# A change to a kernel

A Trainium2 kernel in raw Bass. Each change is traced through the code before it is run; then its result is given, and at the end why.

## The inputs

From the reference program:

~~~python
D_MODEL = 1024
BATCH = 1
SEQ = 256
DEPTH = 4
N_MIXERS = 3
BLOCK = 128
N_BUCKETS = 32
MAX_DISTANCE = 128
N_BIAS_CH = 16
DA_HEADS = 8
DA_QK_DIM = 64
DA_V_DIM = 2 * DA_QK_DIM
SB_HEADS = 16
SB_DIM = D_MODEL // SB_HEADS
SW_Q_HEADS = 16
SW_KV_HEADS = 4
SW_DIM = 64
SW_WINDOW = 128
D_FF = 2752
CONV_W = 3
EPS = 1e-6
NEG = -1e30
N_A = (DEPTH + 2) // 3
N_B = (DEPTH + 1) // 3
N_C = DEPTH // 3
DEPTH_2 = 1
D_MIX = D_MODEL
N_ATTN_HEADS = 8
ATTN_HEAD_DIM = 64
D_ATTN = N_ATTN_HEADS * ATTN_HEAD_DIM
D_POOL = D_MIX - D_ATTN
POOL_WINDOWS = (2, 4, 8, 16)
N_POOL_GROUPS = len(POOL_WINDOWS)
POOL_GROUP_DIM = D_POOL // N_POOL_GROUPS
D_IN = 3 * D_ATTN + D_POOL
MOBA_BLOCK = 256
MOBA_TOPK = 3
Q_CHUNK = 32
N_MEM = 256
XA_HEADS = 4
XA_HEAD_DIM = D_MODEL // XA_HEADS
D_FF_2 = 2816
MACARON_WEIGHT = 0.5
RMS_EPS = 1e-6
_drawn_inputs = setup_inputs
def setup_inputs(seed=0):
    out = dict(first_inputs(seed))
    for name, value in second_inputs(seed + 1).items():
        if name != "x":
            out[name + "_2"] = value
    return out
def setup_inputs(seed=0):
    import zlib
    import numpy as np
    out = dict(_drawn_inputs(seed))
    spreads = {}
    factors = {'sw_sinks': 4.658}
    for name, (base, spread) in spreads.items():
        noise = np.random.default_rng([zlib.crc32(name.encode()), seed]).standard_normal(out[name].shape)
        drawn = base * np.exp(spread * noise) if base else spread * noise
        out[name] = __import__('jax').numpy.asarray(drawn.astype(out[name].dtype))
    for name, factor in factors.items():
        out[name] = (out[name] * factor).astype(out[name].dtype)
    return out
~~~

## The kernel

This version passes the check below. Parts that the changes do not touch are left out, as marked.

~~~python
import math
from contextlib import ExitStack
import numpy as np
import concourse.bass as bass
from concourse import mybir
P = 128
T = 256
D = 1024
KC = D // P
QB = T // P
BW = 256
BE = KC * BW
RING = 3
DEPTH = 4
F1, F2 = 2752, 2816
NSTEP = 11
NLOOP, LSTEPS = 2, 4
PE_NLOOP, PE_LSTEPS = 3, 2
NCH = 2 * NSTEP
HD = 64
N_BUCKETS, MAX_DIST = 32, 128
NEG = -1e30
EPS = 1e-6
TW = 384
MACARON = 0.5
ROOT_HD = 8.0
# ... lines 27 to 29 left out
G_ATTN, G_FFN, G_FINAL = 0, 4, 8
(G_FFN1_PRE, G_FFN1_POST, G_MIX_PRE, G_MIX_POST, G_XA_PRE, G_MEM, G_XA_POST, G_FFN2_PRE,
 G_FFN2_POST) = range(9, 18)
G_POOL, G_SUBLN, NG = 18, 19, 21
AT = {
    "diff": dict(scores=(5, 6, 9, 10, 17, 18, 21, 22), turn=(8, 9, 12, 13, 20, 21, 24, 25),
                 values=(11, 12, 13, 14, 23, 24, 25, 26), back=(13, 14, 15, 16, 25, 26, 27, 28)),
    "stick": dict(scores=(5, 6, 9, 10, 17, 18, 21, 22), parts=(7, 8, 11, 12, 19, 20, 23, 24), suffix=(8, 9, 12, 13, 20, 21, 24, 25),
                  values=(11, 12, 14, 15, 24, 25, 26, 27)),
    "slide": dict(scores=(5, 6, 8, 9, 10, 11, 12, 13), turn=(8, 9, 11, 12, 13, 14, 15, 16),
                  values=(9, 10, 12, 14, 14, 15, 16, 17)),
# ... lines 41 to 46 stand in the diff
    c = dict(n=0, u=0, f=0, stat=0, sqs=0, scaled=0, tree=0, x=4, hd=0, sg=0, rg=0, tk=0, us=0, mix=0, fill=[0, 0])
    out = []
    def stat(ph):
        ph.update(stat=c["stat"], tree=c["tree"])
        c["stat"] += 1
        c["tree"] += 1
        return ph
    def prep(gain):
        ph = stat(dict(kind="prep", gain=gain, act=0, fill=c["fill"][0], sqs=c["sqs"], x=c["x"], r=0))
# ... lines 56 to 60 left out
        ph = stat(dict(kind="bridge", blocks=blocks, src=src, gain=gain, weight=weight, n=c["n"], u=c["u"],
                       sqs=c["sqs"], x=c["x"], bank=4 + (c["u"] + len(blocks)) % 4, before=out[-1],
                       r_turned=r_turned, mem_turned=out[-1].get("mem")))
# ... lines 64 to 73 left out
    def mix(form, blocks, wo, stat, groups=8, rows=(0, 1, 2, 3), **kw):
# ... lines 75 to 86 left out
        ph = dict(kind="ffn", bias_used=c["sg"], index=c["hd"] // NSTEP, F=F, act=0, fill=c["fill"][0] - 1, n=c["n"],
                  u=c["u"], f=c["f"], hd=c["hd"], up=wup, down=wdown, conv=conv, dst=dst, stat=stat, x=c["x"], wide=conv is None, us=c["us"])
# ... lines 89 to 125 left out
        scale=256 ** -0.5)
# ... lines 127 to 130 left out
    for before, ph in zip(out, out[1:]):
# ... lines 132 to 134 left out
def model_kernel(nc, io, out):
    phases, total = plan()
# ... lines 137 to 142 left out
    tree_of = {ph["stat"]: ph["tree"] for ph in phases if ph["kind"] == "prep"}
    with ExitStack() as ctx:
        def sb(name, shape, dt=F32):
            return ctx.enter_context(nc.sbuf_tensor("sb_" + name, shape, dt))
        def sem(name):
            return ctx.enter_context(nc.semaphore(name))
        raw = sb("raw", [P, RING, BE])
        w_hi = sb("w_hi", [P, RING, BE], F32R)
        w_lo = sb("w_lo", [P, RING, BE], F32R)
        x = sb("x", [P, KC, T])
        a_hl = [sb(f"a_hl{i}", [P, 2, KC, T], F32R) for i in range(2)]
        a_hi, a_lo = [t[:, 0, :, :] for t in a_hl], [t[:, 1, :, :] for t in a_hl]
# ... lines 155 to 160 left out
        cw = sb("cw", [P, NCH * 32])
        gains = sb("gains", [P, KC, NG])
        ident = sb("ident", [P, P])
        ones = sb("ones", [P, P])
# ... lines 165 to 172 left out
        lam_s = sb("lam_s", [P, 4])
        lam_fac = sb("lam_fac", [P, 2, 4])
        sink = sb("sink", [P, 16])
# ... lines 176 to 199 left out
        first_rows = kT[0:DEPTH, 4:8, :].rearrange("p c t -> p (c t)")
        x_rows = work[:, 4096:6144].rearrange("p (b d) -> p b d", b=QB)
# ... lines 202 to 207 left out
        rel_rows = y[0:N_BUCKETS, 0, 0:16]
        bucket_rows = y[0:N_BUCKETS, 2:4, :].rearrange("p a b -> p (a b)")[:, 0:TW]
        pin = y[:, 0:4, :]
        win_a = y[:, 4:8, :]
        inv_cnt = bias[:, 8:12, :]
        table_sb = y[0:16, 4:6, :].rearrange("p a b -> p (a b)")[:, 0:TW]
        PS = ctx.enter_context(nc.psum_tensor("ps", [P, 8, 512], F32))
        DB = [PS[:, i, :] for i in range(4)]
# ... lines 216 to 222 stand in the diff
        s_rows = sem("s_rows")
        s_misc = sem("s_misc")
        s_tab_in = sem("s_tab_in")
        s_mem_in = sem("s_mem_in")
# ... lines 227 to 229 left out
        first_hi = sem("first_hi")
        first_lo = sem("first_lo")
        x_first = sem("x_first")
        y_first = sem("y_first")
        s_setup_pe = sem("s_setup_pe")
        s_gain = sem("s_gain")
        s_conv = sem("s_conv")
        s_tab = sem("s_tab")
# ... lines 238 to 242 left out
        s_lam = sem("s_lam")
        s_memT = sem("s_memT")
        raw_ready = [sem(f"raw_ready{i}") for i in range(RING)]
        hi_ready = sem("hi_ready")
        lo_ready = sem("lo_ready")
# ... lines 248 to 253 left out
        x_ready = sem("x_ready")
        act_hi = [sem(f"act_hi{i}") for i in range(2)]
        act_lo = [sem(f"act_lo{i}") for i in range(2)]
        sq_ready = sem("sq_ready")
# ... lines 258 to 318 left out
        def both(ap, n=2):
# ... lines 320 to 385 left out
        def _(sp):
            def load(a, s, dst, src):
                if a >= RING:
                    wait_block(sp, a - RING, s)
                sp.dma_start(dst, src).then_inc(raw_ready[a % RING], 16)
            def slot(a, k):
                return raw[:, a % RING, :].rearrange("p (k n) -> p k n", k=k)
            def small_loads():
                sp.wait_ge(s_rows, 2)
                sp.dma_start(conv_rows[0:24, 0:F1], io["ffn_conv_w"].rearrange("l w (h f) -> (l w h) f", h=2))\
                    .then_inc(s_cin, 16)
                sp.dma_start(conv_rows[24:32, 0:F1], io["ffn_conv_b"].rearrange("l (h f) -> (l h) f", h=2))\
                    .then_inc(s_cin, 16)
                sp.dma_start(lam[:, :, :, :].rearrange("p a b c -> p (a b c)"),
# ... lines 400 to 406 stand in the diff
                        src = io[w][l][:, c0:c0 + BW].rearrange("(k p) n -> p k n", p=P)
                        load(ph["n"] + i, 0, slot(ph["n"] + i, KC), src)
                elif ph["kind"] == "mix":
                    for i, (_, (w, l), c0, _) in enumerate(ph["blocks"]):
                        if ph["n"] + i == RING:
                            small_loads()
# ... lines 413 to 418 stand in the diff
                        if ph["n"] + i == RING + 2:
                            sp.dma_start(poolw[:, :, :], io["pool_w_2"][0].rearrange("g c d -> c g d")).then_inc(s_poolw, 16)
                    for i in range(4):
# ... lines 422 to 424 left out
                        src = io[w][l][row * BW:(row + 1) * BW, :]
                        load(b, 0, slot(b, 2), src.rearrange("(k p) n -> p k n", p=P))
                elif ph["kind"] == "ffn":
                    if ph["dst"] == "tok":
                        sp.wait_ge(s_memT, 4)
                        sp.dma_start(gain_row, io["ffn2_post_g_2"].to_broadcast([P, D])).then_inc(s_gain_row, 16)
                    def up(s0, s, ph=ph):
                        for part in range(2):
                            w, l, c0 = ph["up"][part]
                            b = up_block(ph, s0, part)
                            if packed(ph, s0):
# ... lines 436 to 438 left out
                                wait_block(sp, b - RING)
                                sp.dma_start(slot(b, KC)[:, :, n:2 * n], halves[1]).then_inc(s_half_in, 16)
                                sp.wait_ge(s_half_in, 16 * (2 * ph["index"] + part + 1))
# ... lines 442 to 445 left out
                        if s0 == NSTEP - 1 and "mem" in ph:
                            sp.wait_ge(act_lo[1], 8 * ph["mem"]["fill"])
                            sp.dma_start(x_rows, io["mem_2"][0].rearrange("(b p) d -> p b d", p=P)).then_inc(s_mem_in, 16)
# ... lines 449 to 458 left out
            for q in range(QB):
                for e in range(2):
                    sp.wait_ge(s_outc, 2 * q + e + 1)
                    sp.dma_start(out[0][q * P:(q + 1) * P, e * 512:(e + 1) * 512], v[:, q, e * 512:(e + 1) * 512])\
                        .then_inc(s_out, 16)
            sp.wait_ge(s_out, 64)
# ... lines 465 to 484 left out
        def _(pool):
            links = [0]
            def link(ins):
                links[0] += 1
                ins.then_inc(pool_link, 1)
                pool.wait_ge(pool_link, links[0])
# ... lines 491 to 575 left out
        def mix_act(act, ph, split, root):
# ... lines 577 to 626 left out
            def exps(g):
                sg = ph["sg"] + g
                small, e = sm_small[:, g % 2], sub_small[:, g % 4]
                if form == "cross":
                    act.wait_ge(negmax, g + 1)
                    for q in range(QB):
                        ins = act.activation(prob_x[:, g, q, :], PS[:, 4 + g % 2, q * T:(q + 1) * T], ACT.Exp,
                                             scale=ph["scale"], bias=small[:, 1, q:q + 1],
# ... lines 635 to 651 left out
            def copy_turned(g):
# ... lines 653 to 656 left out
                act.activation(combT[:, g % 2, :], PS[:, 6, 0:3 * P], ACT.Copy).then_inc(pt_ready, 1)
            def scale_values(g):
# ... lines 659 to 670 left out
                act.activation(e[:, 3, :], e[:, 2, :], ACT.Exp, scale=-0.5).then_inc(sub_step, 1)
# ... lines 672 to 674 left out
                for q in range(QB):
                    ins = act.activation(otok[:, g % 2, q, :], PS[:, 7, q * P:(q + 1) * P], ACT.Copy,
                                         scale=e[:, 3, q:q + 1])
                ins.then_inc(otok_ready, 1)
            def out_hi(g):
                act.wait_ge(back_done, 8 * ph["diff"] + g + 1)
                act.activation(a_hi[a][:, g, :], PS[:, back_bank(g), 0:T], ACT.Copy, scale=sub).then_inc(act_hi[a], 1)
            if form == "stick":
                act.wait_ge(s_const, 3)
                act.activation(upper_r[:, :], upper[:, :], ACT.Copy).then_inc(s_exact, 1)
                act.activation(ones_r[:, :], ones[:, :], ACT.Copy).then_inc(s_exact, 1)
            for h in range(2 * (N + 4)):
# ... lines 687 to 699 left out
                else:
                    if h in at.get("pool", ()):
                        pool_hi(at["pool"].index(h))
                    for g in range(ph["groups"]):
                        if at["values"][g] == h:
# ... lines 705 to 717 stand in the diff
                    split(b + 3)
                if form == "stick" and h in at["suffix"]:
                    weights_of(at["suffix"].index(h))
                if h in at["scores"]:
                    (soft_plus if form == "stick" else exps)(at["scores"].index(h))
        @block.scalar
        def _(act):
            act.dma_start(first_rows, io["attn_norm"]).then_inc(s_first, 16)
            act.dma_start(rel_rows, io["rel_bias"]).then_inc(s_tab_in, 16)
            act.dma_start(bucket_rows, io["bucket_of_distance"]).then_inc(s_tab_in, 16)
            def split(a, s=0):
                if a >= NBLOCKS:
                    return
                act.wait_ge(raw_ready[a % RING], 16 * (a // RING + 1) + 16 * s)
                if a >= RING:
                    act.wait_ge(blocks_done, a - RING + 1 + RING * s)
                act.activation(w_hi[:, a % RING, :], raw[:, a % RING, :], ACT.Copy).then_inc(hi_ready, 1)
            def root(si, r=0, bank=3, mul=1.0, loaded=False):
# ... lines 736 to 740 left out
                act.activation(sd[:, :], PS[:, bank, 0:T], ACT.Ln, scale=mul / D, bias=eps_ap(mul)).then_inc(sd_ready, 1)
                act.wait_ge(sd_ready, si + 1)
                act.activation(r_all[:, r, :], sd[:, :], ACT.Exp, scale=-0.5).then_inc(r_ready, 1)
            def square_pair(src, i):
                act.activation(sq[:, 2 * i:2 * i + 2, :], src, ACT.Square).then_inc(sq_ready, 1)
# ... lines 746 to 767 left out
            def prep_hi(ph, i, by_chunk=False):
                for c in (2 * i, 2 * i + 1):
                    if by_chunk and c == 0:
                        act.wait_ge(x_first, 1)
                    else:
                        act.wait_ge(x_ready, ph["x"] - 4 + i + 1)
                    act.activation(a_hi[0][:, c, :], x[:, c, :], ACT.Copy,
                                   scale=gains[:, c, ph["gain"]:ph["gain"] + 1]).then_inc(act_hi[0], 1)
            def mem_hi():
                for i in range(4):
                    act.wait_ge(s_memT, i + 1)
                    for c in (2 * i, 2 * i + 1):
                        act.activation(a_hi[1][:, c, :], UB[i][:, (c % 2) * T:(c % 2 + 1) * T], ACT.Copy,
                                       scale=gains[:, c, G_MEM:G_MEM + 1]).then_inc(act_hi[1], 1)
                    act.activation(sq_mem[:, 2 * i:2 * i + 2, :], UB[i].rearrange("p (c t) -> p c t", c=2), ACT.Square)\
                        .then_inc(sq_mem_ready, 1)
# ... lines 784 to 805 stand in the diff
                    exp_and_ln(act)
                    for i in range(4):
                        if ph["src"] == "y":
                            y_bank_wait(act, ph, i)
                            square_pair(DB[i].rearrange("p (c t) -> p c t", c=2), i)
                        else:
                            act.wait_ge(x_ready, ph["x"] - 4 + i + 1)
                            square_pair(x[:, 2 * i:2 * i + 2, :], i)
                    if ph["blocks"]:
                        split(ph["n"] + 2)
                    root(ph["stat"], 0, ph["bank"], (ph["weight"] or 1.0) ** -2, loaded=True)
# ... lines 817 to 833 left out
                elif kind == "ffn":
                    def up(s0, s, ph=ph):
# ... lines 836 to 842 left out
                        def newest_tap(c):
# ... lines 844 to 854 left out
                            for h in range(2):
                                at = (2 * s0 + c) * 32
                                rw, rb = (ph["conv"] * 3 + 2) * 2 + h, 24 + ph["conv"] * 2 + h
                                act.activation(acc[ps, c, h, :], us[ps, c, h, :], ACT.Identity,
                                               scale=cw[ps, bass.ds(at + rw + 64 * s, 1)],
# ... lines 860 to 909 left out
        def _(pe):
# ... lines 911 to 917 left out
            def square_total(si, tree, bank=3, squares=sq):
                pe.wait_ge(sq_sum, tree + 1)
                if si >= 1 and squares is sq:
                    pe.wait_ge(sd_ready, si)
                pe.matmul(PS[:, bank, 0:T], ones[:, :], squares[:, 0, :], start=True, stop=True, skip_group_check=True)\
                    .then_inc(ss_done, 1)
            def square_total_of_four(ph):
                pe.wait_ge(sd_ready, ph["stat"])
                for c in (0, 1, 6, 7):
                    if c == 0:
                        pe.wait_ge(sq_sum, ph["tree"] + 1)
                    if c == 6:
                        pe.wait_ge(sq_ready, 4 * ph["sqs"] + 4)
                    ins = pe.matmul(PS[:, ph["bank"], 0:T], ones[:, :], sq[:, c, :], start=c == 0, stop=c == KC - 1,
                                    skip_group_check=True)
                ins.then_inc(ss_done, 1)
            def turn_root(r, si, o):
                pe.wait_ge(r_ready, si + 1)
                pe.wait_ge(sd_ready, si + 1)
                for q in range(QB):
                    ins = pe.matmul(o[:, q:q + 1], r_all[0:1, r, q * P:(q + 1) * P], ones[0:1, 0:1], start=True, stop=True,
                                    skip_group_check=True)
                ins.then_inc(rT_done, 1)
            def mem_product(typ, b, o, j, k):
                wh, wl = weights(b, KC)
                js, first, last = slice(j * P, (j + 1) * P), (j, k) == (0, 0), k == KC - 1
                if typ == "mv":
                    return product(o, a_hi[1][:, k, js], a_lo[1][:, k, js], wh[:, k, :], wl[:, k, :], first, last)
                return product(o, wh[:, k, js], wl[:, k, js], a_hi[1][:, k, :], a_lo[1][:, k, :], first, last)
# ... lines 947 to 953 stand in the diff
                for i, (typ, _, _, _) in enumerate(ph["blocks"]):
                    b, u = ph["n"] + i, ph["u"] + i
                    wait_block(pe, b)
                    pe.wait_ge(u_free, u - 3)
                    if ph["mem_turned"] and i == 0:
                        pe.wait_ge(act_hi[1], 8 * ph["mem_turned"]["fill"] + 8)
                        pe.wait_ge(act_lo[1], 8 * ph["mem_turned"]["fill"] + 8)
                        pe.wait_ge(sq_mem_ready, 4)
                    for j in range(2):
                        for k in range(KC):
                            ins = mem_product(typ, b, UB[u % 4][:, j * T:(j + 1) * T], j, k)
# ... lines 965 to 970 left out
            def mix(ph):
                ah, al, a = a_hi[0], a_lo[0], ph["to"]
                N, form, at = len(ph["blocks"]), ph["form"], AT[ph["form"]]
                def project(i, order):
                    typ = ph["blocks"][i][0]
                    wh, wl = weights(ph["n"] + i, KC)
                    for j, k in order:
                        if i == 0 and j == 0:
                            if ph["n"] == 0 and k in (0, 2):
                                pe.wait_ge(first_lo, k // 2 + 1)
                            if ph["n"] == 0 and k == KC // 2:
                                wait_block(pe, 0)
                            pe.wait_ge(act_hi[ph["act"]], 8 * ph["fill"] + k + 1)
                            pe.wait_ge(act_lo[ph["act"]], 8 * ph["fill"] + k + 1)
# ... lines 985 to 1125 left out
                def stick_scores(g):
# ... lines 1127 to 1129 left out
                    for s in range(2):
                        ps, o = slice(s * HD, (s + 1) * HD), PS[:, 4 + s, :]
                        pe.matmul(o[:, 0:T], kT[ps, g, 0:P], qT[ps, g, :], start=True, stop=True, skip_group_check=True)
                        ins = pe.matmul(o[:, T:3 * P], kT[ps, g, P:T], qT[ps, g, P:T], start=True, stop=True,
                                        skip_group_check=True)
                    ins.then_inc(z_done, 1)
                def suffix(g):
# ... lines 1137 to 1142 left out
                    for e, t in enumerate(t_parts(g)):
                        pe.matmul(near, upper_r[:, :], t[:, :, 0:T], start=e == 0, stop=False, skip_group_check=True)
                        pe.matmul(near[:, :, P:T], ones_r[:, :], t[:, :, T:3 * P], start=False, stop=e == 1,
                                  skip_group_check=True)
                        ins = pe.matmul(far, upper_r[:, :], t[:, :, T:3 * P], start=e == 0, stop=e == 1,
                                        skip_group_check=True)
                    ins.then_inc(cs_done, 1)
                def stick_values(g):
                    bank = value_bank("stick", g)
# ... lines 1152 to 1156 left out
                    if before:
                        pe.wait_ge(act_lo[a], 8 * ph["out_fill"] + before[-1] + 1)
                    for s in range(2):
                        z, es = zbuf[:, 2 * (g % 4) + s, :], slice((2 * g + s) * HD, (2 * g + s + 1) * HD)
# ... lines 1161 to 1171 left out
                def values(g):
# ... lines 1173 to 1176 left out
                    pT, es = combT[:, g % 2, :], slice(g * P, (g + 1) * P)
                    pe.matmul(PS[:, 7, 0:P], pT[:, 0:P], v[:, 0, es], start=True, stop=True, skip_group_check=True)
                    pe.matmul(PS[:, 7, P:T], pT[:, P:T], v[:, 0, es], start=True, stop=False, skip_group_check=True)
                    pe.matmul(PS[:, 7, P:T], pT[:, T:T + P], v[:, 1, es], start=False, stop=True,
                              skip_group_check=True).then_inc(pv_done, 1)
                def back(g):
                    pe.wait_ge(otok_ready, 8 * ph["diff"] + g + 1)
                    if g >= 1 and back_bank(g) == back_bank(g - 1):
                        pe.wait_ge(act_lo[a], 8 * ph["out_fill"] + g)
                    elif g >= 2 and back_bank(g) == back_bank(g - 2):
                        pe.wait_ge(act_lo[a], 8 * ph["out_fill"] + g - 1)
                    for q in range(QB):
                        ins = pe.transpose(PS[:, back_bank(g), q * P:(q + 1) * P], otok[:, g % 2, q, :], ident[:, :])
                    ins.then_inc(back_done, 1)
                for h in range(2 * (N + 4)):
                    if h < 2 * N:
                        project_half(h // 2, h % 2)
# ... lines 1194 to 1202 stand in the diff
                        if h in at["suffix"]:
                            suffix(at["suffix"].index(h))
                        if h in at["scores"]:
                            stick_scores(at["scores"].index(h))
# ... lines 1207 to 1225 left out
            def ffn(ph):
                a = ph["act"]
                def up_product(s0, part, c, k):
                    u, wl, cs = ph["u"] + 2 * s0 + c, weights(up_block(ph, s0, part), KC), slice(c * P, (c + 1) * P)
                    if wide(ph, s0):
# ... lines 1231 to 1233 left out
                        return pe.matmul(o[:, T:2 * T], wl[1][:, k, cs], a_hi[a][:, k, :], start=False, stop=k == KC - 1,
                                         skip_group_check=True)
                    return product(UB[u % 4][:, part * T:(part + 1) * T], wl[0][:, k, cs], wl[1][:, k, cs],
                                   a_hi[a][:, k, :], a_lo[a][:, k, :], k == 0 and part == 0, k == KC - 1)
                def wait_slice(k):
                    pe.wait_ge(act_hi[a], 8 * ph["fill"] + k + 1)
                    pe.wait_ge(act_lo[a], 8 * ph["fill"] + k + 1)
# ... lines 1241 to 1291 left out
                def down_by_token(s0, s, wh, wl, last):
# ... lines 1293 to 1296 left out
                    for k, i in order:
                        at, qs, es = 2 * (s0 % 2) + k, slice(i // 2 * P, (i // 2 + 1) * P), slice(i % 2 * 512, (i % 2 + 1) * 512)
# ... lines 1299 to 1351 left out
            def turn_x(ph):
                pe.wait_ge(x_ready, total["x"])
                pe.wait_ge(sd_ready, ph["stat"] + 1)
                for i in range(4):
                    for c in range(4 * (i % 2), 4 * (i % 2) + 4):
                        ins = pe.transpose(DB[i][:, (c % 4) * P:(c % 4 + 1) * P], x[:, c, i // 2 * P:(i // 2 + 1) * P],
                                           ident[:, :])
                ins.then_inc(x_turned, 1)
            def turn_mem(ph):
                pe.wait_ge(s_mem_in, 16)
                pe.wait_ge(u_free, ph["u"] + NCH)
                for c in range(KC):
                    for q in range(QB):
                        ins = pe.transpose(UB[c // 2][:, (c % 2) * T + q * P:(c % 2) * T + (q + 1) * P],
                                           x_rows[:, q, c * P:(c + 1) * P], ident[:, :])
                    if c % 2:
# ... lines 1368 to 1396 stand in the diff
                                       conv_rows[:, at:at + P], ident[0:32, 0:32])
                pe.wait_ge(s_gin, 16 * 13)
                for c in range(KC):
                    at = NSTEP * 32 + (c % 4) * NG
                    ins = pe.transpose(UB[1 + c // 4][:, at:at + NG], gain_rows[:, c * P:(c + 1) * P], ident[0:NG, 0:NG])
                ins.then_inc(s_setup_pe, 1)
            pe.wait_ge(s_gain, 1)
            for ph in phases:
# ... lines 1405 to 1411 left out
        def _(dve):
            links = [0]
            def link(ins):
                links[0] += 1
                ins.then_inc(dve_link, 1)
                dve.wait_ge(dve_link, links[0])
            def split(a, s=0):
                if a < NBLOCKS:
                    dve.wait_ge(hi_ready, a + 1 + RING * s)
                    dve.tensor_tensor(w_lo[:, a % RING, :], raw[:, a % RING, :], w_hi[:, a % RING, :].bitcast(F32),
                                      ALU.subtract).then_inc(lo_ready, 1)
            def wait_root(si):
                dve.wait_ge(r_ready, si + 1)
            def pairs(ap):
                return ap.rearrange("p (c t) -> p c t", c=2)
            def lo_pair(ph, src, i, first=0, last=2):
                a = ph["act"]
                for c in range(2 * i + first, 2 * i + last):
                    dve.wait_ge(act_hi[a], 8 * ph["fill"] + c + 1)
                    dve.scalar_tensor_tensor(out=a_lo[a][:, c, :], in0=src[:, c, :],
                                             scalar=gains[:, c, ph["gain"]:ph["gain"] + 1],
                                             in1=a_hi[a][:, c, :].bitcast(F32), op0=ALU.mult, op1=ALU.subtract)\
                        .then_inc(act_lo[a], 1)
            def square_sum(t):
                link(dve.tensor_tensor(t[:, 0:4, :], t[:, 0:4, :], t[:, 4:8, :], ALU.add))
                link(dve.tensor_tensor(t[:, 0:2, :], t[:, 0:2, :], t[:, 2:4, :], ALU.add))
                dve.tensor_tensor(t[:, 0, :], t[:, 0, :], t[:, 1, :], ALU.add).then_inc(sq_sum, 1)
            def prep(ph):
                dve.wait_ge(sq_ready, 4 * ph["sqs"] + 4)
# ... lines 1441 to 1548 left out
            def mix(ph):
# ... lines 1550 to 1590 left out
                        dve.tensor_scalar(small[:, 1, 0:QB], small[:, 0, 0:QB], -ph["scale"], None, ALU.mult)\
# ... lines 1592 to 1639 left out
                    dve.tensor_scalar(of_group(zbuf, g), PS[:, 4:6, 0:3 * P], ph["scale"], None, ALU.mult)\
# ... lines 1641 to 1673 left out
                def out_lo(g):
                    dve.wait_ge(act_hi[a], 8 * ph["out_fill"] + g + 1)
                    dve.scalar_tensor_tensor(out=a_lo[a][:, g, :], in0=PS[:, back_bank(g), 0:T], scalar=sub,
                                             in1=a_hi[a][:, g, :].bitcast(F32), op0=ALU.mult, op1=ALU.subtract)\
                        .then_inc(act_lo[a], 1)
                for h in range(2 * (N + 4)):
                    i, b = h // 2, ph["n"] + h // 2
                    if h == 3:
                        wait_root(ph["stat"])
# ... lines 1683 to 1707 left out
                    else:
                        if h in at.get("pool", ()):
                            pool_lo(at["pool"].index(h))
                        for g in range(ph["groups"]):
                            if at["values"][g] == h and form != "slide":
                                values_lo(g)
                        if h - 1 in at["scores"]:
# ... lines 1715 to 1721 stand in the diff
                    late = at["parts"][::2] if form == "stick" else ()
                    if h % 2 and i < N + (2 if a == 1 else 3) and h not in late:
                        split(b + 3)
# ... lines 1725 to 1731 stand in the diff
                    else:
                        dve.wait_ge(blocks_done, ph["n"] + N + 4)
                    xs = x[:, 2 * i:2 * i + 2, :]
                    dve.tensor_tensor(xs, pairs(DB[i]), xs, ALU.add).then_inc(x_ready, 1)
                if a == 1:
                    chunk_pairs(ph, finish, ph["n"] + N + 5)
            def ffn(ph):
                def up(s0, s):
# ... lines 1740 to 1744 left out
                    if s0 == 0:
                        wait_root(ph["stat"])
                    def take(c):
# ... lines 1748 to 1771 left out
                        dve.tensor_tensor(us[:, c, :, :], pairs(UB[u % 4]), both(r_all[:, 0, :]), ALU.mult).then_inc(u_free, 1)
# ... lines 1773 to 1795 left out
                    for c in range(2):
# ... lines 1797 to 1805 left out
                        dve.tensor_tensor(hid[ps, c, :], sil[ps, c, :], val, ALU.mult).then_inc(hid_ready, 1)
# ... lines 1807 to 1824 left out
                def finish(i):
                    if i < 3:
                        dve.wait_ge(bank_done, 3 * ph["index"] + i + 1)
                    else:
                        dve.wait_ge(blocks_done, ph["n"] + 3 * NSTEP)
                    xs = x[:, 2 * i:2 * i + 2, :]
                    dve.tensor_tensor(xs, pairs(DB[i]), xs, ALU.add).then_inc(x_ready, 1)
# ... lines 1832 to 1836 left out
            def window_step(i):
                if i == 0:
# ... lines 1839 to 1842 left out
                    link(ins)
                if i < 4:
                    src, dst, sh = (pin if i == 0 else (win_b, win_a)[i % 2]), (win_a, win_b)[i % 2], 1 << i
                    g = slice(i, 4)
                    dve.tensor_copy(dst[:, g, 0:sh], src[:, g, 0:sh])
                    link(dve.tensor_tensor(dst[:, g, sh:T], src[:, g, sh:T], src[:, g, 0:T - sh], ALU.add))
                    return
                for g in range(4):
                    w = (win_a, win_b)[g % 2][:, g, :]
# ... lines 1852 to 1909 stand in the diff
_INS = ["x", "rel_bias", "attn_norm", "ffn_norm", "w_o", "da_w_qkv", "da_lambda", "da_subln", "sb_w_qkv", "sw_w_qkv",
        "sw_sinks", "ffn_w_up", "ffn_conv_w", "ffn_conv_b", "ffn_w_down", "final_norm", "mem_2", "ffn1_pre_g_2",
        "ffn1_w_gate_2", "ffn1_w_up_2", "ffn1_w_down_2", "ffn1_post_g_2", "mix_pre_g_2", "w_in_2", "pool_w_2",
        "pool_scale_2", "w_out_2", "mix_post_g_2", "xa_pre_g_2", "mem_g_2", "xa_wq_2", "xa_wkv_2", "xa_wo_2",
        "xa_post_g_2", "ffn2_pre_g_2", "ffn2_w_gate_2", "ffn2_w_up_2", "ffn2_w_down_2", "ffn2_post_g_2"]
def bucket_of_distance():
    dist = np.maximum(np.arange(TW) - (P - 1), 0)
# ... lines 1917 to 1921 left out
def kernel(**inputs):
# ... lines 1923 to 1925 left out
    arrays, io = {}, {}
    for name in _INS + ["bucket_of_distance"]:
        a = bucket_of_distance() if name == "bucket_of_distance" else np.ascontiguousarray(inputs[name])
        arrays[f"in_{name}"] = a
        io[name] = nc.dram_tensor(f"in_{name}", a.shape, mybir.dt.from_np(a.dtype), kind="ExternalInput").ap()
# ... lines 1931 to 1934 left out
~~~

## The check

Each version is built for the chip and then run in the instruction-level simulator with its race detector on. The run must end, and the outputs must be finite and agree with the reference within bounds. A version can fail by a data race, a semaphore race, a deadlock, NaN or inf, wrong values, a read of memory that it has not written, or a refusal by the build. The simulator fills memory that was never written with NaN and refuses most reads of bytes that still belong to an earlier tile.

## Change 1, to the kernel above

~~~diff
--- before.py
+++ after.py
@@ -41,6 +41,7 @@
     "moba": dict(scores=(9, 10, 13, 14), turn=(12, 13, 16, 17), values=(16, 17, 18, 19), pool=(10, 12)),
     "cross": dict(scores=(5, 6, 8, 10), turn=(8, 9, 11, 13), values=(9, 11, 13, 15)),
 }
+X_TURNED = (2, 3, 5, 6)
 def lambda_init(layer):
     return 0.8 - 0.6 * math.exp(-0.3 * layer)
 def plan():
@@ -216,7 +217,7 @@
         UB = [PS[:, 4 + i, :] for i in range(4)]
         bias_dram = nc.dram_tensor("bias_dram", [16, TW], F32)
         s_const = sem("s_const")
-        s_xin = sem("s_xin")
+        s_xin = [sem(f"s_xin{e}") for e in range(2)]
         s_gin = sem("s_gin")
         s_first = sem("s_first")
         s_cin = sem("s_cin")
@@ -400,7 +401,10 @@
                               io["da_lambda"].rearrange("a b c -> (a b c)").unsqueeze(0).to_broadcast([P, 2 * 4 * HD]))\
                     .then_inc(s_misc, 16)
                 sp.dma_start(sink[:, :], io["sw_sinks"].to_broadcast([P, 16])).then_inc(s_misc, 16)
-            sp.dma_start(x_rows, io["x"][0].rearrange("(b p) d -> p b d", p=P)).then_inc(s_xin, 16)
+            def load_x(e):
+                es = slice(e * D // 2, (e + 1) * D // 2)
+                sp.dma_start(x_rows[:, :, es], io["x"][0][:, es].rearrange("(b p) d -> p b d", p=P)).then_inc(s_xin[e], 16)
+            load_x(0)
             for ph in phases:
                 if ph["kind"] == "bridge":
                     for i, (_, (w, l), c0, _) in enumerate(ph["blocks"]):
@@ -413,6 +417,7 @@
                         src = io[w][l][:, c0:c0 + BW].rearrange("(k p) n -> p k n", p=P)
                         if ph["n"] + i == 0:
                             sp.dma_start(slot(0, KC)[:, 0:4, :], src[:, 0:4, :]).then_inc(s_half_block, 16)
+                            load_x(1)
                             load(0, 0, slot(0, KC)[:, 4:8, :], src[:, 4:8, :])
                             continue
                         load(ph["n"] + i, 0, slot(ph["n"] + i, KC), src)
@@ -705,13 +710,18 @@
                             values_hi(g)
                     if h in at["turn"]:
                         copy_probs(at["turn"].index(h))
-                if h == 1:
+                if h == 1 and ph["n"]:
                     split(b + 2)
                 if h == 3:
                     root(ph["stat"], ph["r"])
+                if h == 3 and ph["n"] == 0:
+                    act.wait_ge(s_setup_pe, 7)
+                    act.activation(cw[:, :].rearrange("p (a b) -> p a b", a=2), PS[:, 5:7, 0:NSTEP * 32], ACT.Copy)\
+                        .then_inc(s_conv, 1)
+                    rest = PS[:, 5:7, NSTEP * 32:NSTEP * 32 + 4 * NG].rearrange("p a (c g) -> p a c g", c=4)
+                    act.activation(gains[:, :, DEPTH:NG].rearrange("p (a c) g -> p a c g", a=2), rest[:, :, :, DEPTH:NG],
+                                   ACT.Copy).then_inc(s_gain, 1)
                 if h == 4 and ph["n"] == 0:
-                    act.wait_ge(s_gain, 2)
-                    act.wait_ge(s_conv, 1)
                     act.wait_ge(s_lam, 1)
                     act.activation(lam_s[:, :], lam_s[:, :], ACT.Exp).then_inc(s_lam, 1)
                 if h % 2 and i < N + 3:
@@ -784,22 +794,30 @@
             def eps_ap(mul):
                 return eps_t[:, (0 if mul == 1.0 else 1):(1 if mul == 1.0 else 2)]
             exp_and_ln(act)
+            def first_chunks(i):
+                act.wait_ge(s_setup_pe, X_TURNED[i])
+                for c in (2 * i, 2 * i + 1):
+                    act.activation(a_hi[0][:, c, :], UB[i][:, (c % 2) * T:(c % 2 + 1) * T], ACT.Copy,
+                                   scale=gains[:, c, G_ATTN:G_ATTN + 1]).then_inc(act_hi[0], 1)
             act.wait_ge(s_gain, 1)
-            prep_hi(phases[0], 0)
+            first_chunks(0)
             act.wait_ge(s_half_block, 16)
             for i in range(2):
                 es = slice(i * BE // 4, (i + 1) * BE // 4)
                 act.activation(w_hi[:, 0, es], raw[:, 0, es], ACT.Copy).then_inc(first_hi, 1)
-            act.wait_ge(s_setup_pe, 6)
-            act.activation(table_sb, UB[1][0:16, 0:TW], ACT.Copy, scale=ROOT_HD).then_inc(s_tab, 1)
-            prep_hi(phases[0], 1)
-            prep_hi(phases[0], 2)
+            first_chunks(1)
+            act.wait_ge(s_setup_pe, 4)
+            act.activation(table_sb, DB[2][0:16, 0:TW], ACT.Copy, scale=ROOT_HD).then_inc(s_tab, 1)
+            first_chunks(2)
             act.wait_ge(raw_ready[0], 16)
             act.activation(w_hi[:, 0, BE // 2:], raw[:, 0, BE // 2:], ACT.Copy).then_inc(hi_ready, 1)
-            prep_hi(phases[0], 3)
-            split(1)
+            first_chunks(3)
+            act.wait_ge(raw_ready[1], 16)
+            act.activation(w_hi[:, 1, 0:BE // 2], raw[:, 1, 0:BE // 2], ACT.Copy).then_inc(first_hi, 1)
+            act.activation(w_hi[:, 1, BE // 2:], raw[:, 1, BE // 2:], ACT.Copy).then_inc(hi_ready, 1)
+            split(2)
             for i in range(4):
-                square_pair(x[:, 2 * i:2 * i + 2, :], i)
+                square_pair(UB[i].rearrange("p (c t) -> p c t", c=2), i)
             for ph in phases[1:]:
                 kind = ph["kind"]
                 if kind == "bridge":
@@ -947,7 +965,7 @@
             def bridge(ph):
                 if not ph["blocks"]:
                     square_total_of_four(ph)
-                    keep_warm((ph["u"] + 3) % 4, 12)
+                    keep_warm(4 + (ph["u"] + 3) % 4, 12)
                     return
                 if ph["r_turned"]:
                     turn_root(1, ph["stat"] - 1, UB[(ph["u"] + 3) % 4])
@@ -1194,9 +1212,9 @@
                     else:
                         out_half(h // 2 - N, h % 2)
                     if h == 3:
-                        square_total(ph["stat"], tree_of[ph["stat"]])
                         if ph["n"] == 0:
                             setup_rest()
+                        square_total(ph["stat"], tree_of[ph["stat"]])
                     if form == "stick":
                         if h in at["values"]:
                             stick_values(at["values"].index(h))
@@ -1368,29 +1386,33 @@
                         ins.then_inc(s_memT, 1)
             def keep_warm(bank, n):
                 for _ in range(n):
-                    pe.matmul(UB[bank][:, 0:P], ones[:, :], ident[:, :], start=True, stop=True, skip_group_check=True)
+                    pe.matmul(PS[:, bank, 0:P], ones[:, :], ident[:, :], start=True, stop=True, skip_group_check=True)
             pe.wait_ge(s_const, 2)
-            keep_warm(3, 3)
+            keep_warm(1, 3)
             pe.wait_ge(s_first, 16)
             for c in range(KC):
-                ins = pe.transpose(UB[0][:, c * DEPTH:(c + 1) * DEPTH], first_rows[:, c * P:(c + 1) * P],
+                ins = pe.transpose(DB[3][:, c * DEPTH:(c + 1) * DEPTH], first_rows[:, c * P:(c + 1) * P],
                                    ident[0:DEPTH, 0:DEPTH])
             ins.then_inc(s_setup_pe, 1)
-            keep_warm(3, 6)
-            pe.wait_ge(s_xin, 16)
-            for c in range(KC):
-                for q in range(QB):
-                    ins = pe.transpose(DB[c // 2][:, (c % 2) * T + q * P:(c % 2) * T + (q + 1) * P],
-                                       x_rows[:, q, c * P:(c + 1) * P], ident[:, :])
-                if c % 2:
-                    ins.then_inc(s_setup_pe, 1)
-            pe.wait_ge(s_tab_in, 32)
-            pe.matmul(UB[1][0:16, 0:TW], rel_rows, bucket_rows, start=True, stop=True, skip_group_check=True)\
-                .then_inc(s_setup_pe, 1)
-            keep_warm(3, 6)
+            keep_warm(1, 2)
+            for e in range(2):
+                pe.wait_ge(s_xin[e], 16)
+                for c in range(4 * e, 4 * e + 4):
+                    for q in range(QB):
+                        ins = pe.transpose(UB[c // 2][:, (c % 2) * T + q * P:(c % 2) * T + (q + 1) * P],
+                                           x_rows[:, q, c * P:(c + 1) * P], ident[:, :])
+                    if c % 2:
+                        ins.then_inc(s_setup_pe, 1)
+                if e == 0:
+                    pe.wait_ge(s_tab_in, 32)
+                    pe.matmul(DB[2][0:16, 0:TW], rel_rows, bucket_rows, start=True, stop=True, skip_group_check=True)\
+                        .then_inc(s_setup_pe, 1)
+                    keep_warm(1, 3)
             def setup_rest():
                 pe.wait_ge(s_cin, 32)
                 pe.wait_ge(s_tab, 1)
+                pe.wait_ge(x_ready, 4)
+                pe.wait_ge(sq_ready, 4)
                 for j in range(NCH):
                     at = j * P if j < NCH - 1 else F1 - P
                     ins = pe.transpose(UB[1 + j // NSTEP][:, (j % NSTEP) * 32:(j % NSTEP) * 32 + 32],
@@ -1715,7 +1737,7 @@
                             sums(at["scores"].index(h - 1))
                         if form == "moba" and 4 <= h < 9:
                             window_step(h - 4)
-                    if h == 1:
+                    if h == 1 and ph["n"]:
                         split(b + 2)
                     if h == 3 and ph["n"] == 0:
                         setup_rest()
@@ -1725,7 +1747,10 @@
                     if h - 1 in late:
                         split(b + 2)
                     if h == 4 and ph["n"] == 0:
-                        lambdas()
+                        lambdas(0)
+                    if h == 7 and ph["n"] == 0:
+                        sub_gains()
+                        lambdas(1)
                 def finish(i):
                     if i < 3:
                         dve.wait_ge(wo_bank, 3 * ph["index"] + i + 1)
@@ -1852,58 +1877,63 @@
                     link(dve.tensor_tensor(w, w, inv_cnt[:, g, :], ALU.mult))
                     dve.tensor_tensor(w, w, pin[:, g, :], ALU.subtract).then_inc(win_ok, 1)
             def setup_rest():
-                dve.wait_ge(s_setup_pe, 7)
-                dve.tensor_copy(cw[:, :].rearrange("p (a b) -> p a b", a=2), PS[:, 5:7, 0:NSTEP * 32]).then_inc(s_conv, 1)
-                rest = PS[:, 5:7, NSTEP * 32:NSTEP * 32 + 4 * NG].rearrange("p a (c g) -> p a c g", c=4)
-                dve.tensor_copy(gains[:, :, DEPTH:NG].rearrange("p (a c) g -> p a c g", a=2),
-                                rest[:, :, :, DEPTH:NG]).then_inc(s_gain, 1)
                 dve.wait_ge(s_misc, 32)
                 prod = lam[:, :, 0:4:2, :]
                 link(dve.tensor_tensor(prod, lam[:, :, 0:4:2, :], lam[:, :, 1:4:2, :], ALU.mult))
                 dve.tensor_reduce(lam_s[:, :].rearrange("p (a b) -> p a b", a=2), prod, AX_X, ALU.add).then_inc(s_lam, 1)
-            def lambdas():
+            def lambdas(j):
+                l = (0, 3)[j]
+                if j == 0:
+                    dve.wait_ge(s_lam, 2)
+                    dve.wait_ge(s_const, 4)
+                e = lam_s[:, 2 * j:2 * j + 2]
+                link(dve.tensor_tensor(lam_fac[:, j, 1:2], e[:, 1:2], e[:, 0:1], ALU.subtract))
+                link(dve.tensor_scalar(lam_fac[:, j, 3:4], lam_fac[:, j, 1:2], -lambda_init(l), None, ALU.add))
+            def sub_gains():
                 dve.wait_ge(s_gain, 2)
-                dve.wait_ge(s_conv, 1)
-                dve.wait_ge(s_lam, 2)
-                dve.wait_ge(s_const, 4)
                 for j, l in enumerate((0, 3)):
-                    e = lam_s[:, 2 * j:2 * j + 2]
-                    link(dve.tensor_tensor(lam_fac[:, j, 1:2], e[:, 1:2], e[:, 0:1], ALU.subtract))
-                    link(dve.tensor_scalar(lam_fac[:, j, 3:4], lam_fac[:, j, 1:2], -lambda_init(l), None, ALU.add))
-                    if j == 0:
-                        link(dve.tensor_scalar(sink[:, :], sink[:, :], -1.0, None, ALU.mult))
                     g = gains[:, 0, G_SUBLN + j:G_SUBLN + j + 1]
-                    link(dve.tensor_scalar(g, g, 1.0 - lambda_init(l), None, ALU.mult))
+                    ins = dve.tensor_scalar(g, g, 1.0 - lambda_init(l), None, ALU.mult)
+                link(ins)
+                link(dve.tensor_scalar(sink[:, :], sink[:, :], -1.0, None, ALU.mult))
             dve.memset(gain_rows, 0.0).then_inc(s_rows, 1)
             dve.memset(conv_rows[:, F1:], 0.0).then_inc(s_rows, 1)
             dve.memset(eps_t[:, 0:1], EPS)
             dve.memset(eps_t[:, 1:2], EPS * MACARON ** -2)
             dve.wait_ge(s_setup_pe, 1)
-            dve.tensor_copy(gains[:, :, 0:DEPTH], UB[0][:, 0:KC * DEPTH].rearrange("p (c g) -> p c g", c=KC))\
+            dve.tensor_copy(gains[:, :, 0:DEPTH], DB[3][:, 0:KC * DEPTH].rearrange("p (c g) -> p c g", c=KC))\
                 .then_inc(s_gain, 1)
             def take_x(i):
-                dve.wait_ge(s_setup_pe, i + 2)
-                dve.tensor_copy(x[:, 2 * i:2 * i + 2, :], pairs(DB[i])).then_inc(x_ready, 1)
+                dve.tensor_copy(x[:, 2 * i:2 * i + 2, :], pairs(UB[i])).then_inc(x_ready, 1)
+            def first_low(i):
+                for c in (2 * i, 2 * i + 1):
+                    dve.wait_ge(act_hi[0], c + 1)
+                    dve.scalar_tensor_tensor(out=a_lo[0][:, c, :], in0=UB[i][:, (c % 2) * T:(c % 2 + 1) * T],
+                                             scalar=gains[:, c, G_ATTN:G_ATTN + 1], in1=a_hi[0][:, c, :].bitcast(F32),
+                                             op0=ALU.mult, op1=ALU.subtract).then_inc(act_lo[0], 1)
+            def low_of(slot, es):
+                return dve.tensor_tensor(w_lo[:, slot, es], raw[:, slot, es], w_hi[:, slot, es].bitcast(F32), ALU.subtract)
             def first_quarter(i):
-                es = slice(i * BE // 4, (i + 1) * BE // 4)
                 dve.wait_ge(first_hi, i + 1)
-                dve.tensor_tensor(w_lo[:, 0, es], raw[:, 0, es], w_hi[:, 0, es].bitcast(F32), ALU.subtract)\
-                    .then_inc(first_lo, 1)
+                low_of(0, slice(i * BE // 4, (i + 1) * BE // 4)).then_inc(first_lo, 1)
+            dve.wait_ge(s_gain, 1)
+            first_low(0)
+            first_quarter(0)
+            first_quarter(1)
+            first_low(1)
+            first_low(2)
+            dve.wait_ge(hi_ready, 1)
+            low_of(0, slice(BE // 2, BE)).then_inc(lo_ready, 1)
+            first_low(3)
+            dve.wait_ge(first_hi, 3)
+            low_of(1, slice(0, BE // 2))
+            dve.wait_ge(hi_ready, 2)
+            low_of(1, slice(BE // 2, BE)).then_inc(lo_ready, 1)
             take_x(0)
             take_x(1)
-            dve.wait_ge(s_gain, 1)
-            lo_pair(phases[0], x, 0)
-            first_quarter(0)
+            split(2)
             take_x(2)
-            first_quarter(1)
-            lo_pair(phases[0], x, 1)
             take_x(3)
-            dve.wait_ge(hi_ready, 1)
-            dve.tensor_tensor(w_lo[:, 0, BE // 2:], raw[:, 0, BE // 2:], w_hi[:, 0, BE // 2:].bitcast(F32), ALU.subtract)\
-                .then_inc(lo_ready, 1)
-            for i in (2, 3):
-                lo_pair(phases[0], x, i)
-            split(1)
             prep(phases[0])
             for ph in phases[1:]:
                 {"prep": prep, "bridge": bridge, "ffn": ffn, "mix": mix, "final": final}[ph["kind"]](ph)
~~~

### Trace

1. Hunks in order.
- `X_TURNED = (2, 3, 5, 6)`: new thresholds for `s_setup_pe`.
- `s_xin` becomes two semaphores; `load_x(e)` loads 512 of the 1024 columns of `x_rows`; `load_x(1)` follows the first half of block 0.
- ACT mix: the first mix skips `split(2)` at h == 1. At h == 3 ACT copies PSUM banks 5 and 6 into `cw` and `gains`. The waits on `s_gain`, `s_conv` at h == 4 go.
- ACT prologue: `first_chunks` reads UB (banks 4 to 7), table read from DB[2], block 1 split in halves, `split(2)`, squares from UB.
- PE: `keep_warm` takes an absolute bank; `setup_rest` precedes `square_total`; gains go to DB[3], x to UB, table to DB[2]; two new waits in `setup_rest`.
- DVE: `lambdas(j)` and `sub_gains` separated; prologue reads UB, and `take_x` comes late.

2. `s_setup_pe` by hand. Gain transposes give 1. For e=0, c=1 gives 2 and c=3 gives 3; the table matmul gives 4. For e=1, c=5 gives 5 and c=7 gives 6. `setup_rest` gives 7. `X_TURNED` 2, 3, 5, 6 matches pairs 0 to 3, and the table wait of 4 matches. Only PE increments it, so no value is ambiguous.

3. The x loads. The halves are columns 0:512 and 512:1024; chunks 0 to 3 and 4 to 7 read exactly those. Each half has its own semaphore, so partial counts of 16 cannot mix, which is the hazard the Trainium skill warns of under its DMA semaphore section. This closes.

4. Weight counts. ACT: `first_hi` 1, 2 (block 0), `hi_ready` 1, `first_hi` 3 (block 1, first half), `hi_ready` 2, then `split(2)` gives 3. DVE: `first_lo` 1, 2; `lo_ready` 1; `wait_ge(first_hi, 3)`, half of block 1 with no increment; `wait_ge(hi_ready, 2)`, second half gives `lo_ready` 2; `split(2)` gives 3. DVE is a strict FIFO, so the later increment covers the first half. At h == 1 both mixes skip block 2 and both take block 3 by `split(b + 3)`. No block is lost or doubled.

5. Does `first_low` read a finished bank? It waits `act_hi[0] >= c + 1`, and ACT had waited `X_TURNED[i]`, so the transposes of UB[i] are complete. `take_x` has no wait of its own, but follows `first_low(3)`, thus `act_hi` of 8 and `s_setup_pe` of 6. `gains` columns 0:4 are covered by `dve.wait_ge(s_gain, 1)`.

6. Bank contention: after `act_hi` 1, DVE may read UB[0] columns 0:256 while ACT reads columns 256:512. The squares and `take_x` also read the same banks unordered. The PSUM page of the Trainium skill says that reads against reads by two engines on one bank and quadrant do raise a collision on silicon. Here no data is written in the pair, so a detector of conflicting accesses has no write to report; whether the simulator also flags reads against reads cannot be settled from the print. The mem path has ACT read UB[i] for two copies and a square, and the DVE partner there is left out. This stays a small open risk.

7. Could PE overwrite UB before `take_x` or the squares finish? The first UB write in the printed mix is `setup_rest`, into `UB[1 + j // NSTEP]`, after `x_ready >= 4` and `sq_ready >= 4`. Scores start at h = 5, later in PE order. The banks of `project_half` are left out, and `square_total` uses bank 3 at h == 3. If projections use DB, the new x location is untouched. Gains in DB[3] are read before `pe.wait_ge(s_gain, 1)` passes. Table in DB[2]: `first_chunks(2)` follows the table copy on ACT, so PE's wait on `act_hi` of 5 in block 0 orders that copy before blocks 1 and 2. The warm-up matmuls in bank 1 are PE's own.

8. Does moving `setup_rest` ahead of `square_total` make a cycle? PE needs `s_cin` 32, `s_tab` 1, `x_ready` 4, `sq_ready` 4, `s_gin` 208. `s_cin` comes from `small_loads` at block 3, which waits only for the two memsets. `x_ready` needs DVE past `split(2)`, which needs ACT's `split(2)`, which needs block 2's load; blocks 0 to 2 load without a reuse wait. `sq_ready` comes from ACT after it. None needs `ss_done`. DVE `prep` gives `sq_sum`, PE then gives `ss_done`, ACT's `root` passes, and only then ACT waits for 7, already reached. The `s_gin` loads are left out and not altered. No cycle appears.

9. The copy of conv and gains now on ACT. It reads banks 5:7, columns 0:352, into 704 columns of `cw`, shapes equal; `rest` is a partition dim plus three free dims, and ACT may read PSUM. It waits `s_setup_pe` 7. What orders PE's first write of bank 5 at the scores of h = 5 or 6 behind this read? Earlier it was a DVE read ahead of DVE's later work. Now ACT's h == 4 `Exp` on `lam_s` follows the copy, and DVE's `lambdas(0)` waits `s_lam` 2. DVE results after that are ordered behind the copy. Whether PE's first scores wait for such a result, or for an ACT result after h == 3, lies in the score and take lines left out. The block splits do not close it: ACT splits block 4 after the copy, but PE needs that block only at h = 8. The question remains open, the largest one.

10. Later readers of `gains` and `cw`. ACT now reads what ACT wrote, and its own waits are gone. DVE's `sub_gains` at h == 7 waits `s_gain` 2; the `gains` copy is ACT's instruction after the `cw` copy, so FIFO completion covers both. DVE increments after that, such as `act_lo` in `out_lo`, carry the order on to PE and back to ACT by the FFN. Bridges and preps come after the mix.

11. `lambdas(0)` writes `lam_fac[:, 0, 3]` at h == 4, before the first diff results (scores 5, turn 8). `sub_gains` scales the two sub-norm columns at h == 7; the first `back` is h = 13, and the turned probabilities need later DVE or ACT work. `lambdas(1)` serves layer 3. `sink` is negated once, outside the loop as before it was only at j == 0. The factors 1 - lambda_init(l) are unchanged. `lam_s` after `Exp` covers both pairs, and DVE waits at j = 0.

12. `keep_warm`: the bridge call passes 4 + (u+3)%4 to `PS`, the same bank as `UB[(u+3)%4]`. Prologue calls use bank 1, never a bank with live data. Other callers, if any, are not printed.

13. Weighing. Counts, order of semaphores and values agree at every printed place. The riskiest new access is ACT's read of banks 5 and 6 at h == 3 against PE's first scores, closed only partly by the `s_lam` chain; next is the shared reading of UB by ACT and DVE. A fault, if one exists, would be met as a race. The `x_ready` and `sq_ready` waits added in `setup_rest` close the main danger, the overwrite of x in UB. The forecast is a pass with that reservation.

Verdict before the run: it passes the check (chance of passing: 66 in 100).

### Result

The version failed with a data race.

~~~text
PsumBankConflict: PSUM bank conflict (core 0): DVE READ(ps) and the earlier Activation READ(ps) both use PSUM bank 4, partitions 0-31, and nothing orders them: the earlier instruction is Activation instruction #5 and engine DVE is only synchronized with Activation instructions through #4.
Prior Instruction I-1265 : ACT Activation out=[dt.float32r@sb_a_hl0_set+256:[[4096, 128], [1, 256]]] in=[dt.float32@ps_set+2304:[[4096, 128], [1, 256]], 0, dt.float32@sb_gains_set+21:[[168, 128], [1, 1]], 0] func=ActivationFunctionType.Copy  update:S[act_hi0]++1
Current Instruction I-16638 : DVE TensorScalarPtr wait:S[act_hi0]>=1 out=[dt.float32r@sb_a_hl0_set+2048:[[4096, 128], [1, 256]]] in=[dt.float32@ps_set+2048:[[4096, 128], [1, 256]], dt.float32@sb_gains_set:[[168, 128], [1, 1]], dt.float32@sb_a_hl0_set:[[4096, 128], [1, 256]]] op0=AluOpType.mult reverse0=False op1=AluOpType.subtract reverse1=False apply_transpose=False is_tensor_scalar_addr=False is_scalar_tensor_tensor=True is_tensor_tensor_scan=False negate_second_output=False  update:S[act_lo0]++1
~~~

## Trying a fix

Step 6 found it: I-1265 is `first_chunks(0)` at c = 1, I-16638 `first_low(0)` at c = 0, in bank 4, released by `act_hi0` 1. The squares and `take_x` repeat the slip; step 9's copy needs an edge to PE. Each bank needs one reader at a time.

~~~diff
--- before.py
+++ after.py
@@ -818,4 +818,5 @@
             split(2)
             for i in range(4):
+                act.wait_ge(x_ready, i + 1)
                 square_pair(UB[i].rearrange("p (c t) -> p c t", c=2), i)
             for ph in phases[1:]:
@@ -1216,4 +1217,6 @@
                             setup_rest()
                         square_total(ph["stat"], tree_of[ph["stat"]])
+                    if h == 4 and ph["n"] == 0:
+                        pe.wait_ge(s_gain, 2)
                     if form == "stick":
                         if h in at["values"]:
@@ -1908,5 +1911,5 @@
             def first_low(i):
                 for c in (2 * i, 2 * i + 1):
-                    dve.wait_ge(act_hi[0], c + 1)
+                    dve.wait_ge(act_hi[0], 2 * i + 2)
                     dve.scalar_tensor_tensor(out=a_lo[0][:, c, :], in0=UB[i][:, (c % 2) * T:(c % 2 + 1) * T],
                                              scalar=gains[:, c, G_ATTN:G_ATTN + 1], in1=a_hi[0][:, c, :].bitcast(F32),
~~~

DVE now starts on UB[i] after both ACT copies, and ACT squares it after `take_x(i)`, DVE's last read there. The squares follow ACT's `split(2)`, which DVE needs first, so no cycle arises. PE's wait at h == 4 puts the scores behind ACT's copy of banks 5 and 6; that copy needs `ss_done` and `s_setup_pe` 7, both issued at h == 3. Left-out bank users and take lines remain the risk. Chance of passing: 83 in 100.

The patched version passed the check.

The run confirms the patch as a whole in the simulator; it was not run on a chip. The wait for `2 * i + 2` cures the reported overlap, and `x_ready` orders the squares, a hunk that no run tested alone. "step 9's copy needs an edge to PE" is a guess at left-out score and take lines: no run shows the need, so `s_gain` 2 may be surplus order. Given up is the overlap of the two engines within a bank.

## Why change 1 failed

The rule that decides the case is on the PSUM page of the Trainium skill: two engines may not access one bank and 32-partition quadrant at the same time, reads against reads and disjoint columns included. Before the change `prep_hi` and `lo_pair` read `x` in SBUF, so a wait per chunk was enough.

On a chip. The skill page measured ScalarE-read against VectorE-read on one bank and quadrant: `PSUM_COLLISION`, with mostly wrong data for colliding readers. Harm needs overlap in time, which this order invites. This kernel on a chip: not run.

The trace in hindsight. Step 6 had the pair before the run, and cited the page that makes reads against reads a collision. It then relied on "a detector of conflicting accesses has no write to report" and kept the pair as "a small open risk".

Step 5 tested only whether the transposes were complete, not whether ACT had left the bank. Step 13 ranked this certain lack of order, visible in printed lines, below the suspicion of step 9, which rests on left-out ones, and held that the order of semaphores agrees "at every printed place".

The failing run did not report step 9's suspicion. The patched version adds a wait for it, so its pass does not tell whether the copy of banks 5 and 6 was already ordered before the scores.

To carry over. When a change moves two engines' source from SBUF to PSUM, recheck every per-chunk wait by bank and quadrant, reads against reads included: each access must be ordered before or after every access of the other engine to that bank and quadrant, which a wait for the chunk it needs does not give.
